# A change to a kernel

A Trainium2 kernel in raw Bass. Each change is traced through the code before it is run; then its result is given, and at the end why.

## The inputs

From the reference program:

~~~python
D_MODEL = 1024
BATCH = 1
SEQ = 512
DEPTH = 1
D_MIX = 2 * D_MODEL
D_CONV = D_MIX // 2
D_LRU = D_MIX - D_CONV
CONV_GROUPS = 8
LRU_HEADS = 8
LRU_HEAD_DIM = D_LRU // LRU_HEADS
CONV_KERNEL = 31
SHORT_CONV = 4
LRU_C = 8.0
D_IN = 3 * D_CONV + 2 * D_LRU
EPS = 1e-6
N_META = 16
GRID_W = 64
Q_BLOCK = 128
ROPE_THETA = 10000.0
MLA_HEADS = 4
Q_LORA = 256
KV_LORA = 128
NOPE_DIM = 128
ROPE_DIM = 64
V_DIM = 128
QK_DIM = NOPE_DIM + ROPE_DIM
GQA_HEADS = 4
GQA_KV_HEADS = 2
GQA_DIM = 128
AXIAL_HALF = GQA_DIM // 2
MLA_WIDTH = MLA_HEADS * V_DIM
GQA_WIDTH = GQA_HEADS * GQA_DIM
MIX_WIDTH = MLA_WIDTH + GQA_WIDTH
IN_SPLITS = (Q_LORA, KV_LORA, ROPE_DIM, GQA_HEADS * GQA_DIM, GQA_KV_HEADS * GQA_DIM, GQA_KV_HEADS * GQA_DIM)
IN_COLS = sum(IN_SPLITS)
IN_OFFSETS = tuple(int(o) for o in np.cumsum(IN_SPLITS)[:-1])
N_EXPERTS = 32
TOP_K = 4
D_FF = D_MODEL
SWIGLU_LIMIT = 7.0
SWIGLU_ALPHA = 1.702
RMS_EPS = 1e-6
LN_EPS = 1e-5
DEEPNORM_ALPHA = (2.0 * DEPTH) ** 0.25
def setup_inputs(seed=0):
    out = dict(first_inputs(seed))
    for name, value in second_inputs(seed + 1).items():
        if name != "x":
            out[name + "_2"] = value
    return out
def setup_inputs(seed=0):
    import zlib
    import numpy as np
    out = dict(_drawn_inputs(seed))
    spreads = {}
    factors = {'dw_b': 4.444,
     'cln_b': 6.888,
     'pw2_b': 3.803,
     'br': 8.0,
     'bi': 4.67,
     'g_q_a_2': 4.67,
     'g_q_gqa_2': 5.606,
     'g_k_gqa_2': 5.089,
     'b_router_2': 3.538,
     'b_gate_up_2': 8.0,
     'b_down_2': 6.41,
     'ln2_b_2': 2.853}
    for name, (base, spread) in spreads.items():
        noise = np.random.default_rng([zlib.crc32(name.encode()), seed]).standard_normal(out[name].shape)
        drawn = base * np.exp(spread * noise) if base else spread * noise
        out[name] = __import__('jax').numpy.asarray(drawn.astype(out[name].dtype))
    for name, factor in factors.items():
        out[name] = (out[name] * factor).astype(out[name].dtype)
    return out
~~~

## The kernel

This version passes the check below. Parts that the changes do not touch are left out, as marked.

~~~python
from contextlib import ExitStack
import math
import concourse.bass as bass
from concourse import mybir
F32 = mybir.dt.float32
F32R = mybir.dt.float32r
I32 = mybir.dt.int32
U32 = mybir.dt.uint32
ALU = mybir.AluOpType
ACT = mybir.ActivationFunctionType
AX = mybir.AxisListType
P = 128
# ... lines 13 to 24 left out
E = 32
TOPK = 4
# ... lines 27 to 30 left out
NONE = 4096.0
# ... lines 32 to 90 left out
def program(nc, a, out, h1_dram, y_dram):
    slot_rows = nc.dram_tensor("slot_rows", (P * BLOCKS, 2), F32, kind="Internal").ap()
    slot_blocks = slot_rows.rearrange("(p b) w -> p b w", b=BLOCKS)
    with ExitStack() as ctx:
        sems = {}
        def sig(name):
            if name not in sems:
                sems[name] = ctx.enter_context(nc.semaphore(name))
            return sems[name]
        def sb(name, shape, dt=F32):
            return ctx.enter_context(nc.sbuf_tensor(name, shape, dt))
        ps = ctx.enter_context(nc.psum_tensor("ps", [P, 8, 512], F32))
# ... lines 103 to 117 left out
        with nc.sbuf_tensor("arena_head", [P, R_FROM], F32):
            with nc.sbuf_tensor("arena_r", [P, R_TO - R_FROM], F32R) as arena_r:
# ... lines 120 to 251 left out
        gT = m3.take(T, of=arena_r)
# ... lines 253 to 267 left out
        gates = m3.take(TC, TOPK)
        dcur = m3.take(TC, 2)
        cum3 = m3.take(E)
        oh1 = gsig[:, 0, :].rearrange("p (t n) -> p t n", t=TC)
# ... lines 272 to 302 left out
        idx_first = sb("idx_first", [P, 2], I32)
        slot_first = sb("slot_first", [P, 2])
        idx_g, idx_s, gate_s = slots[:, 0:1].bitcast(I32), slots[:, 2:3].bitcast(I32), slots[:, 3:4]
        pair_rows = slots[:, 4:36].rearrange("p (j w) -> p j w", w=2)
# ... lines 307 to 507 left out
        def _(pool):
# ... lines 509 to 533 left out
            pool.wait_ge(sig("slots_made"), 2)
# ... lines 535 to 589 left out
            def store_pairs(lo, hi):
                for j in range(lo, hi):
                    nc.gpsimd.indirect_dma_start(out=slot_rows, out_offset=bass.IndirectOffsetOnAxis(row_at[:, j:j + 1], 0), in_=pair_rows[:, j, :],
                                                 in_offset=None, bounds_check=last_slot, oob_is_err=True).then_inc(sig("slots_stored"), 16)
            pool.wait_ge(sig("idx0_ready"), 1)
            gather(idx_first[:, 0:1])
            pool.wait_ge(sig("oh_ready"), 1)
# ... lines 597 to 611 left out
            pool.wait_ge(sig("slots_made"), 3)
            store_pairs(0, 2)
            pool.wait_ge(sig("idx0_ready"), 4)
            pool.wait_ge(sig("xt_ps"), 2)
            gather(idx_first[:, 1:2])
            store_pairs(2, 8)
            pool.wait_ge(sig("y_ready"), 1)
            pool.wait_ge(sig("idx0_ready"), 3)
# ... lines 620 to 655 left out
        def _(pe):
# ... lines 657 to 690 left out
                    for x_, w_ in ((0, 0), (0, 1), (1, 0)):
                        for dst, kk in keys:
                            i = mm(dst, mine[0][x_], mine[1][w_][:, kk], start=((x_, w_) == (0, 0)), stop=(hh >= HM and x_ == 1))
                    if hh < HM:
                        first, part = qpT[qt][-1] if hh >= qpT[qt][-1][0] else qpT[qt][0]
                        j = hh - first
                        for kr in (krT, krT_lo):
                            for dst, kk in keys:
                                i = mm(dst, part[:, j // 2, j % 2, :], kr[:, kk], start=False, stop=(kr is krT_lo))
                    i.then_inc(sig("scores_ps"), 1)
                def turn(u):
                    if u >= 1:
                        pe.wait_ge(sig("probT"), 2 * u)
                    pe.wait_ge(sig("prob"), u + 1)
                    for c in range(TC):
                        i = nc.tensor.transpose(ps[:, 4, c * P:(c + 1) * P], pr[:, u % 2, c * P:(c + 1) * P], IDENT)
                    i = nc.tensor.transpose(ps[0:META, 5, 0:P], pr[:, u % 2, T:L], IDENT)
                    i.then_inc(sig("probT_ps"), 1)
                def weigh(u):
                    hh, qt = UNITS[u]
                    pe.wait_ge(sig("probT"), 2 * (u + 1))
                    if u >= 2:
                        pe.wait_ge(sig("o_taken"), u - 1)
                    for c in range(LC):
                        r = rows_of(c)
                        if hh < HM:
                            val = vm[0:r, c, hh * P:(hh + 1) * P]
                        else:
                            val = zC[0:r, c, 256 + (hh - HM) // 2 * P:256 + ((hh - HM) // 2 + 1) * P]
                        i = mm(ps[:, 6 + u % 2, 0:P], pT[0:r, u % 2, c * P:(c + 1) * P], val, start=(c == 0), stop=(c == LC - 1))
                    i.then_inc(sig("o_ps"), 1)
                pe.wait_ge(sig("qk_lo"), LO_END)
                scores(0)
                scores(1)
                for u in range(len(UNITS)):
                    turn(u)
                    if u >= 1:
                        weigh(u - 1)
                    if u >= len(UNITS) - 2:
                        turn_o(u - len(UNITS) + 2)
                    if u + 2 < len(UNITS):
                        scores(u + 2)
                weigh(len(UNITS) - 1)
            def turn_o(t):
                pe.wait_ge(sig("o_norm"), 2 * (t + 1))
                for k in range(KD):
                    i = nc.tensor.transpose(ps[:, TURN_BANK[t] + k // 4, (k % 4) * P:(k % 4 + 1) * P], o_tok[:, t, k * P:(k + 1) * P], IDENT)
                i.then_inc(sig("oT_ps"), 1)
            def item_index(one, bank):
                for c in range(TC):
                    i = mm(ps[:, bank, 0:2], one[:, c, :], dcur[:, c, :], start=(c == 0), stop=(c == TC - 1))
                i.then_inc(sig("idx_ps"), 1)
            def turn(x, bank):
                for k in range(4):
                    i = nc.tensor.transpose(ps[:, bank, k * P:(k + 1) * P], x[:, k * P:(k + 1) * P], IDENT)
                return i
            def experts(pe):
                def running(lo, hi, lhs, cols, start, stop):
                    return mm(ps[:, 3 if lo < TC else 2, lo % TC * E:(lo % TC + hi - lo) * E], cst(lhs), cols, start=start, stop=stop)
                every = routed.rearrange("p t e -> p (t e)")
                pe.wait_ge(sig("masks"), TC)
                running(0, 3, "before", every[:, 0:3 * E], True, False)
                running(1, 3, "ones", every[:, 0:2 * E], False, False)
                running(2, 3, "ones", every[:, 0:E], False, True)
                running(3, 4, "ones", cum3, True, False)
                pe.wait_ge(sig("masks"), TC + 1)
                running(3, 4, "before", routed[:, 3, :], False, True).then_inc(sig("lists_ps"), 1)
                running(4, 5, "ones", cum3, True, False)
                running(4, 5, "ones", routed[:, 3, :], False, True).then_inc(sig("lists_ps"), 1)
                pe.wait_ge(sig("masks"), TC + 2)
                pe.wait_ge(sig("pads_zero"), 6)
                for c in range(TC):
                    i = nc.tensor.transpose(ps[:, 5, c * P:(c + 1) * P], gm4[:, c, :], IDENT)
                    if c < 2:
                        i.then_inc(sig(("hi_used", "lo_used")[c]), (SPLITS, SPLITS // 2)[c])
# ... lines 766 to 774 stand in the diff
                pe.wait_ge(sig("over_ready"), 2)
# ... lines 776 to 781 stand in the diff
                n_items = pe.value_load(nint[0:1, 0:1], min_val=E, max_val=E + 16)
                with pe.Fori(0, n_items) as i:
                    def product(c, banks, lhs, k, x_, w_, start, stop):
                        w = split[:, w_, c % SPLITS, :]
                        for q in range(2):
                            m = mm(ps[:, banks + q, :], lhs[:, x_, k, :], w[:, q * 512:(q + 1) * 512], start=start, stop=stop)
                        return m
                    def pair(p, banks, lhs, k, start, stop):
                        for n_ in range(2):
                            c = 2 * p + n_
                            pe.wait_ge(sig("hi_ready"), i * CHUNKS + (c + 1))
                            product(c, banks, lhs, k + n_, 0, 0, start and n_ == 0, False)
                            if p == 10 and n_ == 0:
                                pe.wait_ge(sig("at_lo"), i * 2 + 4)
                            product(c, banks, lhs, k + n_, 1, 0, False, False).then_inc(sig("hi_used"), 1)
                            if p == 9 and n_ == 0:
                                turns_within()
                        pe.wait_ge(sig("lo_ready"), i * PAIRS + (LEAD + p + 1))
                        product(2 * p, banks, lhs, k, 0, 1, False, False)
                        product(2 * p + 1, banks, lhs, k + 1, 0, 1, False, stop).then_inc(sig("lo_used"), 1)
                    def turns_within():
                        pe.wait_ge(sig("act_ready"), i * 2 + 2)
                        turn(actv[:, 512:1024], 6).then_inc(sig("at_ps"), 1)
                        pe.wait_ge(sig("gathered"), i * 16 + 32)
                        turn(xe[:, 0:512], 7).then_inc(sig("xt_ps"), 1)
                        turn(xe[:, 512:1024], 1).then_inc(sig("xt_ps"), 1)
                    pe.wait_ge(sig("xt_lo"), i * 2 + 2)
                    for half in range(2):
# ... lines 810 to 815 stand in the diff
                                    pe.wait_ge(sig("eo_ready"), i + 1)
                                for q in range(2):
                                    mm(ps[:, 2 * half + q, :], eo[:], bgu[:, half * D + q * 512:half * D + (q + 1) * 512], start=False, stop=False)
                            if half == 1 and p == 2:
                                pe.wait_ge(sig("act_ready"), i * 2 + 1)
                                turn(actv[:, 0:512], 6).then_inc(sig("at_ps"), 1)
                            pair(4 * half + p, 2 * half, xTs, 2 * p, p == 0, p == 3)
                    pe.wait_ge(sig("y_ready"), i + 1)
                    for p in range(4):
                        if p == 0:
                            pe.wait_ge(sig("at_lo"), i * 2 + 3)
                        if p == 2:
                            pe.wait_ge(sig("at_hi"), i * 2 + 2)
                        pair(8 + p, 4, aTs, 2 * p, p == 0, p == 3)
                def shares(t):
                    for q in range(2):
                        mm(ps[:, SUM_BANK[t] + q, :], gT[:, t * P:(t + 1) * P], bdown[:, q * 512:(q + 1) * 512], start=True, stop=False)
                def rows_so_far(t, lo, hi):
                    pe.wait_ge(sig(f"side{t}_in"), 16 * (2 * N_MOD // 4 + 1))
                    for q in range(lo, hi):
                        mm(ps[:, SUM_BANK[t] + q, :], IDENT, ybuf[t][:, q * 512:(q + 1) * 512], start=False, stop=False)
                def last_item(t, part):
                    for q in range(2):
                        i = mm(ps[:, SUM_BANK[t] + q, :], oh_last[:, t, :], y_last[part][:, q * 512:(q + 1) * 512], start=False, stop=(part == 1))
                    return i
                shares(0)
                rows_so_far(0, 0, 2)
                wait_alone(pe, sig("y_ready"), n_items + 1)
                pe.wait_ge(sig("oh_ready"), 3)
                last_item(0, 0)
                wait_alone(pe, sig("xt_lo"), n_items * 2 + 2)
                shares(1)
                rows_so_far(1, 0, 1)
                wait_alone(pe, sig("y_ready"), n_items + 2)
                last_item(0, 1).then_inc(sig("sum_ps"), 1)
                rows_so_far(1, 1, 2)
                for t in range(1, TC):
                    if t > 1:
                        shares(t)
                        rows_so_far(t, 0, 2)
                    last_item(t, 0)
                    last_item(t, 1).then_inc(sig("sum_ps"), 1)
            pe.wait_ge(sig("crep"), 1)
            for kk in range(KD):
                pe.wait_ge(sig("xsq"), kk + 1)
                mm(ps[:, 4, :], crep[:, 0, :], rep[:, kk % 2, :], start=(kk == 0), stop=(kk == KD - 1)).then_inc(sig("xsq_summed"), 1)
            pe.wait_ge(sig("const_in"), 16)
            def mod_columns(g):
                for m in range(KD):
                    if m % 2 == 0:
                        pe.wait_ge(sig("mod_used"), MOD_DONE[4 * g + 3] - 3 + m // 2)
                    i = mm(ps[:, 5 + g, m:m + 1], mod_acc[:, g * D + m * P:g * D + (m + 1) * P], ONE, start=True, stop=True)
                i.then_inc(sig("mod_cols"), 1)
            def first_products(part):
                w = first_tile.rearrange("p (k n) -> p k n", k=KD)
                for half in range(2):
                    for k in range(4 * part, 4 * part + 4):
                        if half == 0:
                            pe.wait_ge(sig("hT"), k + 1)
                        i = mm(ps[:, half, :], w[:, k, half * P:(half + 1) * P], hT[:, k, :], start=(k == 0), stop=(k == KD - 1))
                    if part == 1:
                        i.then_inc(sig("u_ready"), 1)
            mod_columns(0)
            pe.wait_ge(first_ready, 16)
            first_products(0)
            mod_columns(1)
            first_products(1)
            def split_tile(s):
                pe.wait_ge(sig("w_hi"), split_count(s))
                pe.wait_ge(sig("w_lo"), split_count(s))
                return split_parts(s)
            THREE = ((0, 0), (1, 0), (0, 1))
            def gate_rows(n):
                if n == 0:
                    pe.wait_ge(sig("crep"), KD + 1)
                wait_tile(pe, T_GATE + n)
# ... lines 892 to 1159 left out
        def _(act):
# ... lines 1161 to 1416 left out
                    act.wait_ge(sig("o_ps"), u - 1)
                A(pT[:, u % 2, 0:T], ps[:, 4, :], ACT.Copy).then_inc(sig("probT"), 1)
                A(pT[0:META, u % 2, T:LC * P], ps[0:META, 5, 0:P], ACT.Copy).then_inc(sig("probT"), 1)
            def mix_high(i):
                n, kk = i // 4, i % 4
                if kk == 0:
                    wait_tile(act, T_O + n)
                    mix_free(act, n)
                    if n == 3:
                        act.wait_ge(sig("w_lo"), N_SPLIT + 4)
                dst = mix_parts(n)[0]
                A(dst[:, kk * 512:(kk + 1) * 512], tile(T_O + n)[:, kk * 512:(kk + 1) * 512], ACT.Copy,
                  scale=ch("g_o", 4 * (n // 2) + kk)).then_inc(sig("w_hi"), 1)
            def o_scale(t):
                for g in range(2):
                    act.wait_ge(sig("o_taken"), 8 * t + 4 * g + 4)
                    st.link(A(o_junk, o_tok[:, t, g * 512:(g + 1) * 512].rearrange("p (a b) -> p a b", a=2), ACT.Square, accum_out=o_ss[:, 2 * t + g:2 * t + g + 1]))
                c_ = slice(2 * t, 2 * t + 2)
                st.link(A(o_ln[:, c_], o_ss[:, c_], ACT.Ln, scale=1.0 / 512, bias=cst("eps6")))
                A(o_rstd[:, c_], o_ln[:, c_], ACT.Exp, scale=-0.5).then_inc(sig("o_rstd"), 1)
            def oT_high(t):
                act.wait_ge(sig("oT_ps"), t + 1)
                for q in range(2):
                    A(oT[t][:, 0, 4 * q:4 * q + 4, :], ps[:, TURN_BANK[t] + q, :].rearrange("p (k n) -> p k n", k=4), ACT.Copy).then_inc(sig("oT"), 1)
            def h1_rstd(t):
                act.wait_ge(sig("ln_var"), t + 1)
                st.link(A(ln_ln[:, t:t + 1], bn_mv[:, t, 1:2], ACT.Ln, bias=cst("eps5")))
                A(ln_rstd[:, t:t + 1], ln_ln[:, t:t + 1], ACT.Exp, scale=-0.5).then_inc(sig("ln_rstd"), 1)
            def h1_out(t):
                act.wait_ge(sig("h1T_ps"), t + 1)
                for q in range(2):
                    A(h1T[:, t % 2, 4 * q:4 * q + 4, :], ps[:, OUT_BANK[t] + q, :].rearrange("p (k n) -> p k n", k=4), ACT.Copy).then_inc(sig("h1T"), 1)
            probs(0)
            for u in range(len(UNITS)):
                if u + 1 < len(UNITS):
                    probs(u + 1)
                turned(u)
                if 2 <= u < 10:
                    mix_high(u - 2)
                if u % 8 == 1 and u >= 9:
                    o_scale(u // 8 - 1)
                if u >= len(UNITS) - 2:
                    oT_high(u - len(UNITS) + 2)
            o_scale(TC - 1)
            oT_high(2)
            for i in range(8, 12):
                mix_high(i)
            oT_high(3)
            for i in range(12, 16):
                mix_high(i)
            act.wait_ge(sig("bgu_in"), 32)
            act.wait_ge(sig("pads_zero"), 5)
            A(bgu[:], bgu_raw, ACT.Copy).then_inc(sig("bgu_hi"), 1)
            act.wait_ge(sig("bias_in"), 48)
            A(bdown, bdown_raw, ACT.Copy).then_inc(sig("bgu_hi"), 1)
            h1_rstd(0)
            h1_rstd(1)
            h1_out(0)
            h1_rstd(2)
            h1_out(1)
            h1_out(2)
            h1_rstd(3)
            def gate_exp(t):
                act.wait_ge(sig("best"), t + 1)
                A(gates[:, t, :], v8[:, t, 0:TOPK], ACT.Exp, bias=nv0[:, t:t + 1], accum_out=gsum[:, t:t + 1]).then_inc(sig("gate_exp"), 1)
            for t in range(TC - 1):
                gate_exp(t)
            h1_out(3)
            gate_exp(TC - 1)
            act.wait_ge(sig("gate_exp"), TC)
            A(unused, ONE, ACT.Sigmoid)
            act.wait_ge(sig("turned_gates"), 1)
            A(gT, ps[:, 5, :], ACT.Copy).then_inc(sig("gT"), 1)
            def high(x, q, bank, signal):
                A(x[:, 0, 4 * q:4 * q + 4, :], ps[:, bank, :].rearrange("p (k n) -> p k n", k=4), ACT.Copy).then_inc(signal, 1)
            for q in range(2):
                act.wait_ge(sig("xt_ps"), q + 1)
                high(xTs, q, 7 - 6 * q, sig("xt_hi"))
            act.wait_ge(sig("list_ready"), 1)
            n_items = act.value_load(nint[0:1, 0:1], min_val=E, max_val=E + 16)
            def output(n):
                act.wait_ge(sig("lo_used"), n * PAIRS + SPLITS // 2)
                act.wait_ge(sig("slot_s_in"), n * 16 + 16)
                A(ysb, ps[:, 4:6, :].rearrange("p a b -> p (a b)"), ACT.Copy, scale=gate_s[:]).then_inc(sig("y_ready"), 1)
            with act.Fori(0, n_items) as i:
                def split_high(lo, hi):
                    for c in range(lo, hi):
                        if c % 2 == 0:
                            j = c // 2
                            act.wait_ge(tile_ready[j % SLOTS], i * 32 + 16 * (loads_before[j % SLOTS] + j // SLOTS + 1))
                        act.wait_ge(sig("hi_used"), i * CHUNKS + (c + 1))
                        if c % 2 == 0:
                            act.wait_ge(sig("lo_ready"), i * PAIRS + (c // 2 + 1))
                        A(split[:, 0, c % SPLITS, :], chunk(c), ACT.Copy).then_inc(sig("hi_ready"), 1)
                def sigmoid(half):
                    act.wait_ge(sig("lo_used"), i * PAIRS + (4 * (half + 1) + SPLITS // 2))
                    gu = ps[:, 2 * half:2 * half + 2, :].rearrange("p b (n o) -> p (b n) o", o=2)
                    A(glu[:, half, :], gu[:, :, 0], ACT.Relu, scale=-1.0, bias=top).then_inc(sig("glu_ready"), 1)
                    act.wait_ge(sig("glu_ready"), i * 2 + (half + 1))
                    A(gsig[:, half, :], glu[:, half, :], ACT.Sigmoid, scale=-SWALPHA, bias=sig_top).then_inc(sig("gsig_ready"), 1)
                split_high(0, 4)
                output(i)
                split_high(4, 12)
                sigmoid(0)
                split_high(12, 16)
                act.wait_ge(sig("at_ps"), i * 2 + 1)
                high(aTs, 0, 6, sig("at_hi"))
                split_high(16, 19)
                sigmoid(1)
                split_high(19, 22)
                act.wait_ge(sig("at_ps"), i * 2 + 2)
                high(aTs, 1, 6, sig("at_hi"))
                for q in range(2):
                    act.wait_ge(sig("xt_ps"), i * 2 + 3 + q)
                    high(xTs, q, 7 - 6 * q, sig("xt_hi"))
                split_high(22, 24)
            act.wait_ge(sig("lo_used"), n_items * PAIRS + SPLITS // 2)
            act.wait_ge(sig("slot_s_in"), n_items * 16 + 16)
            A(y_last[0], ps[:, 4:6, :].rearrange("p a b -> p (a b)"), ACT.Copy, scale=gate_s[:]).then_inc(sig("y_ready"), 1)
            nc.scalar.preload_act_table_set("natural_log_exp_and_others")
            def last_rstd(t):
                act.wait_ge(sig("ln_var"), TC + t + 1)
                st.link(A(ln_ln[:, t:t + 1], bn_mv[:, t, 1:2], ACT.Ln, bias=eps5y))
                A(ln_rstd[:, t:t + 1], ln_ln[:, t:t + 1], ACT.Exp, scale=-0.5).then_inc(sig("ln_rstd"), 1)
            for t in range(TC - 1):
                last_rstd(t)
                act.wait_ge(sig("ln2_vec"), t + 1)
                act.wait_ge(sig("ln_rstd"), TC + t + 1)
                A(ybuf[t], ybuf[t], ACT.Copy, scale=ln_rstd[:, t:t + 1]).then_inc(sig("ln2_normed"), 1)
            last_rstd(TC - 1)
        @block.vector
        def _(dve):
            V = nc.vector
            st = Steps(dve, sig("dve_step"))
            dve.wait_ge(sig("c_sig"), 1)
            V.tensor_tensor(c_act, ch("c", 0, 8), c_sig, ALU.mult).then_inc(sig("vectors"), 1)
            st.link(V.tensor_scalar(lam_neg, ch("lam", 0, 8), -1.0, None, ALU.mult))
            V.tensor_tensor(lam_abs, ch("lam", 0, 8), lam_neg, ALU.max).then_inc(sig("vectors"), 1)
            dve.wait_ge(sig("vectors"), 1)
            def mod_sum(i):
                g, c0 = i // 4, i // 4 * D
                dve.wait_ge(sig(f"side{i % 4}_in"), 32 * (i // 4 + 1))
                if i > 0:
                    dve.wait_ge(sig("mod_used"), MOD_DONE[i - 1])
                for kk in range(2):
                    k = 2 * (i % 4) + kk
                    src = mod_tile(i)[:, kk * D:(kk + 1) * D]
                    if k == 0:
                        st.link(V.tensor_scalar(mod_acc[:, c0:c0 + D], src, c_act[:, k:k + 1], None, ALU.mult))
                    elif k < KD - 1:
                        j = V.scalar_tensor_tensor(mod_acc[:, c0:c0 + D], src, c_act[:, k:k + 1], mod_acc[:, c0:c0 + D], ALU.mult, ALU.add)
                        if kk == 1:
                            j.then_inc(sig("mod_used"), 1)
                        else:
                            st.link(j)
                    else:
                        for q in range(4):
# ... lines 1574 to 1585 left out
            def rest_of(lo, hi):
                for k in range(lo, hi):
                    dve.wait_ge(sig("hT_hi"), k + 1)
                    V.tensor_tensor(hT_low[k], hT[:, k, :], hT_hi[k], ALU.subtract).then_inc(sig("hT_low"), 1)
# ... lines 1590 to 1643 left out
            def weights_low(s):
# ... lines 1645 to 1648 left out
                V.tensor_tensor(lo[:, c_], tile(ring_tile(s))[:, c_], hi[:, c_], ALU.subtract).then_inc(sig("w_lo"), 1)
            def lru_vec(j):
                r, ig, s, al = (lru[:, q, :] for q in range(4))
                dve.wait_ge(sig("logs"), j + 1)
                V.tensor_tensor(r, r, s, ALU.subtract).then_inc(sig("logd"), 1)
# ... lines 1654 to 1667 left out
            V.tensor_scalar(fill_i[:, :, 0], cst("tok", TC - 1, TC).to_broadcast([P, BLOCKS]), float(P), None,
                            ALU.add).then_inc(sig("slots_made"), 1)
            V.memset(fill[:, :, 1], 0.0).then_inc(sig("slots_made"), 1)
            for n in range(N_IN):
# ... lines 1672 to 1702 left out
                else:
# ... lines 1704 to 1710 left out
                    if n == 19:
                        dve.wait_ge(sig("mod_cols"), 3)
                        for k in range(KD):
                            V.tensor_tensor(vc[:, k, :], vc[:, k, :], ps[:, 4, :], ALU.subtract).then_inc(sig("v_pass"), 1)
# ... lines 1715 to 1722 left out
                        for k in range(KD):
                            dve.wait_ge(sig("v_act"), 2 * KD + k + 1)
                            V.tensor_tensor(vc_lo[k], vc[:, k, :], vc_hi[k], ALU.subtract).then_inc(sig("v_pass"), 1)
# ... lines 1726 to 1732 left out
            for k in range(4, KD):
                dve.wait_ge(sig("parts_hi"), k - 3)
                V.tensor_tensor(ylru_lo[k], ylru[:, k, :], ylru_hi[k], ALU.subtract).then_inc(sig("parts"), 1)
# ... lines 1736 to 1740 left out
            for n in range(N_PW2):
# ... lines 1742 to 1744 left out
                for m in (2 * n, 2 * n + 1):
                    dve.wait_ge(sig("parts_hi"), 4 + m + 1)
                    V.tensor_tensor(scs_lo[m], scs[:, m, :], scs_hi[m], ALU.subtract).then_inc(sig("parts"), 1)
                weights_low(n + 2)
            for k in range(4):
                dve.wait_ge(sig("parts_hi"), 4 + KD + k + 1)
                V.tensor_tensor(ylru_lo[k], ylru[:, k, :], ylru_hi[k], ALU.subtract).then_inc(sig("parts"), 1)
# ... lines 1752 to 1792 left out
            def norm_apply(i):
                t = ORDER[i]
                r = rows_of(t)
                for q in range(2):
                    c_ = slice(q * 512, (q + 1) * 512)
                    src = h_half[:, t, :] if q == 0 and t < TC else h[0:r, t, c_]
                    st.go(V.scalar_tensor_tensor(h[0:r, t, c_], src, bn_mv[0:r, t, 0:1], rows1[0:r, 1, c_], ALU.subtract, ALU.mult))
# ... lines 1800 to 1802 left out
            def h_low(i):
                t = ORDER[i]
                for q in range(2):
                    dve.wait_ge(sig("hT2"), max(2 * i + q + 1, 2))
                    V.tensor_tensor(hz[t][:, 1, 4 * q:4 * q + 4, :], turned_h(i, q), hz[t][:, 0, 4 * q:4 * q + 4, :], ALU.subtract).then_inc(sig("hT_lo"), 1)
# ... lines 1808 to 1845 left out
            def rotate(dst1, dst2, x1, x2_, cos, sin, t1, t2, signal=None):
                st.go(V.tensor_tensor(t1, x1, cos, ALU.mult))
                st.link(V.tensor_tensor(t2, x2_, sin, ALU.mult))
                st.link(V.tensor_tensor(dst1, t1, t2, ALU.subtract))
# ... lines 1850 to 1898 left out
            def lo_of(low_, ps_, high_):
                V.tensor_tensor(low_, ps_, high_, ALU.subtract).then_inc(sig("qk_lo"), 1)
# ... lines 1901 to 1909 left out
            def kg_low(t):
                r = rows_of(t)
                dve.wait_ge(sig("turned"), AT_C + t + 1)
                for g in range(2):
                    i = V.tensor_tensor(kgT_lo[g][:, t * P:t * P + r], ps[:, 2 + t % 2, g * P:g * P + r], kgT[:, g, t * P:t * P + r], ALU.subtract)
# ... lines 1915 to 1921 left out
            def qp_low(t):
                dve.wait_ge(sig("qkn"), QP_DONE[t])
                for first, part in qpT[t]:
                    lower = part[ROPE:P]
                    i = V.tensor_tensor(lower, rope_ps(t, first, part)[ROPE:P], lower, ALU.subtract)
                i.then_inc(sig("qk_lo"), 1)
            def rotate_qp(t):
# ... lines 1929 to 1940 left out
                st.link(V.tensor_tensor(dv[:, :, :, 0, :], both(t1), both(t2), ALU.subtract))
# ... lines 1942 to 2007 left out
            def mix_low(i):
# ... lines 2009 to 2014 left out
                V.scalar_tensor_tensor(lo[:, c_], tile(T_O + n)[:, c_], ch("g_o", 4 * (n // 2) + kk), hi[:, c_], ALU.mult, ALU.subtract).then_inc(sig("w_lo"), 1)
# ... lines 2016 to 2021 left out
            def oT_low(t):
                for q in range(2):
                    dve.wait_ge(sig("oT"), 2 * t + q + 1)
                    V.tensor_tensor(oT[t][:, 1, 4 * q:4 * q + 4, :], ps[:, TURN_BANK[t] + q, :].rearrange("p (k n) -> p k n", k=4),
                                    oT[t][:, 0, 4 * q:4 * q + 4, :], ALU.subtract).then_inc(sig("oT_lo"), 1)
# ... lines 2027 to 2046 left out
            V.tensor_tensor(bgu[E:2 * E, :], bgu_raw[E:2 * E, :], bgu[E:2 * E, :], ALU.subtract).then_inc(sig("bgu_lo"), 1)
            V.tensor_tensor(bdown[2 * E:3 * E, :], bdown_raw[2 * E:3 * E, :], bdown[2 * E:3 * E, :], ALU.subtract).then_inc(sig("bgu_lo"), 1)
            def h1_norm(t):
                dve.wait_ge(sig("o_used"), (2, 3, 4, 6)[t])
                for half in range(2):
                    c_ = slice(half * 512, (half + 1) * 512)
                    st.go(V.scalar_tensor_tensor(h1[:, t, c_], h[:, t, c_], ALPHA, ps[:, OUT_BANK[t] + half, :], ALU.mult, ALU.add))
                st.wait()
                for q in range(2):
                    st.go(V.bn_stats(bn_part[:, t, 6 * q:6 * q + 6], h1[:, t, q * 512:(q + 1) * 512]))
                st.wait()
                V.bn_aggr(bn_mv[:, t, :], bn_part[:, t, :]).then_inc(sig("ln_var"), 1)
                if t == 0:
                    dve.wait_ge(sig("ln_rows_in"), 32)
                dve.wait_ge(sig("ln_var"), t + 1)
                st.link(V.scalar_tensor_tensor(h1[:, t, :], h1[:, t, :], bn_mv[:, t, 0:1], ln_rows[:, 0, :], ALU.subtract, ALU.mult))
                dve.wait_ge(sig("ln_rstd"), t + 1)
                V.scalar_tensor_tensor(h1[:, t, :], h1[:, t, :], ln_rstd[:, t:t + 1], ln_rows[:, 1, :], ALU.mult, ALU.add).then_inc(sig("h1_ready"), 1)
            def spread(x, n):
                return x.rearrange("p (m o) -> p m o", o=1).to_broadcast([P, x.shape[1], n])
            def over_k(x, n):
                return x.rearrange("p (t k) e -> p t e k", t=n)
            def choose(t):
                k_ = slice(TOPK * t, TOPK * (t + 1))
                dve.wait_ge(sig("logits_ps"), t + 1)
                st.link(V.tensor_tensor(logit[:, t, :], ps[:, OUT_BANK[t], 0:E], qk_rows[:, 2 * P:2 * P + E], ALU.add))
                st.link(V.max(v8[:, t, :], logit[:, t, :]))
                V.tensor_scalar(nv0[:, t:t + 1], v8[:, t, 0:1], -1.0, None, ALU.mult).then_inc(sig("best"), 1)
                st.link(V.max_index(i8[:, t, :], v8[:, t, :], logit[:, t, :]))
                st.link(V.tensor_copy(if4[:, k_], i8[:, t, 0:TOPK]))
                st.link(V.tensor_tensor(mk[:, k_, :], cst("iota", 0, E).rearrange("p (o e) -> p o e", o=1).to_broadcast([P, TOPK, E]),
                                        spread(if4[:, k_], E), ALU.is_equal))
                V.tensor_reduce(routed[:, t:t + 1, :], over_k(mk[:, k_, :], 1), AX.X, ALU.add).then_inc(sig("masks"), 1)
            def gates_of(lo, hi):
                n, k_ = hi - lo, slice(TOPK * lo, TOPK * hi)
                dve.wait_ge(sig("gate_exp"), hi)
                st.link(V.reciprocal(gsum[:, lo:hi], gsum[:, lo:hi]))
                st.link(V.scalar_tensor_tensor(gates[:, lo:hi, :], gates[:, lo:hi, :], 1.0 / ALPHA, spread(gsum[:, lo:hi], TOPK), ALU.mult, ALU.mult))
                st.link(V.tensor_tensor(mkt[:, k_, :], mk[:, k_, :], spread(gates[:, lo:hi, :].rearrange("p t k -> p (t k)"), E), ALU.mult))
                st.link(V.tensor_reduce(gmat[:, lo:hi, :], over_k(mkt[:, k_, :], n), AX.X, ALU.add))
                return V.tensor_copy(gm4[:, lo:hi, E:3 * E].rearrange("p t (o e) -> p t o e", o=2),
                                     gmat[:, lo:hi, :].rearrange("p t (o e) -> p t o e", o=1).to_broadcast([P, n, 2, E]))
            def one_hot(dst, expert):
                V.tensor_tensor(dst, cst("iota").rearrange("p (o e) -> p o e", o=1).to_broadcast([P, TC, P]),
                                posm[:, :, expert:expert + 1].to_broadcast([P, TC, P]), ALU.is_equal).then_inc(sig("oh_ready"), 1)
            def low(x, q, bank, signal):
                V.tensor_tensor(x[:, 1, 4 * q:4 * q + 4, :], ps[:, bank, :].rearrange("p (k n) -> p k n", k=4),
                                x[:, 0, 4 * q:4 * q + 4, :], ALU.subtract).then_inc(signal, 1)
            for t in range(TC - 1):
                h1_norm(t)
            dve.wait_ge(sig("o_used"), 5)
            choose(0)
            h1_norm(TC - 1)
            for t in range(1, TC - 1):
                choose(t)
            dve.wait_ge(sig("masks"), TC - 1)
            st.link(V.tensor_tensor(cum3, routed[:, 0, :], routed[:, 1, :], ALU.add))
            V.tensor_tensor(cum3, cum3, routed[:, 2, :], ALU.add).then_inc(sig("masks"), 1)
            st.go(gates_of(0, TC - 1))
            st.go(V.tensor_scalar(dcur[:, :, 0], cst("tok"), -NONE, None, ALU.add))
            st.go(V.tensor_scalar(spare, cst("tok", TC - 1, TC), float(P), None, ALU.add))
            st.go(V.tensor_copy(pair_rows_i[:, :, 0].rearrange("p (t k) -> p t k", t=TC), spread(cst("tok"), TOPK)))
            st.go(V.memset(top, LIMIT))
            st.go(V.memset(eps5y, EPS_LN2 / ALPHA ** 2))
            st.link(V.tensor_scalar(over_b, cst("over_t"), 1.0 / P, NONE / P, ALU.mult, ALU.add))
            st.go(V.scalar_tensor_tensor(over_b, cst("over_e"), 4.0, over_b, ALU.mult, ALU.add))
            st.go(V.memset(sig_top, SWALPHA * LIMIT))
            st.go(V.tensor_copy(eint[0:1, 0:E], cst("iota", 0, E)[0:1, :]))
            st.go(V.tensor_scalar(bint[0:1, 0:E], cst("iota", 0, E)[0:1, :], 4.0, None, ALU.mult))
            V.memset(glu[:, 0, 0:1], 0.0).then_inc(sig("lin_ready"), 2)
            V.memset(glu[:, 1, 0:1], 0.0).then_inc(sig("at_lo"), 2)
            both_rows(V.tensor_tensor, 0)
            V.memset(mark[:, 1:2], 0.0).then_inc(sig("lo_ready"), LEAD)
            st.wait()
            choose(TC - 1)
            gates_of(TC - 1, TC).then_inc(sig("masks"), 1)
            dve.wait_ge(sig("masks"), TC + 2)
            st.go(V.tensor_copy(dcur[:, :, 1], gm4[:, :, 0]))
            dve.wait_ge(sig("lists_ps"), 1)
# ... lines 2126 to 2132 stand in the diff
            dve.wait_ge(sig("idx_ps"), 1)
# ... lines 2134 to 2148 stand in the diff
            st.link(V.tensor_tensor(ftmp, feq, over_b, ALU.mult))
# ... lines 2150 to 2158 stand in the diff
            dve.wait_ge(sig("lin_ready"), 2)
            dve.wait_ge(sig("at_lo"), 2)
            dve.wait_ge(sig("list_ready"), 1)
            n_items = dve.value_load(nint[0:1, 0:1], min_val=E, max_val=E + 16)
            with dve.Fori(0, n_items) as i:
                def split_low(p):
                    s_ = slice(2 * p % SPLITS, 2 * p % SPLITS + 2)
                    dve.wait_ge(sig("hi_ready"), i * CHUNKS + (2 * p + 2))
                    dve.wait_ge(sig("lo_used"), i * PAIRS + (p + 1))
                    V.tensor_tensor(split[:, 1, s_, :].rearrange("p a b -> p (a b)"), chunk_pair(p),
                                    split[:, 0, s_, :].rearrange("p a b -> p (a b)"), ALU.subtract).then_inc(sig("lo_ready"), 1)
                def clip_linear(half):
                    dve.wait_ge(sig("glu_ready"), i * 2 + (half + 1))
                    gu = ps[:, 2 * half:2 * half + 2, :].rearrange("p b (n o) -> p (b n) o", o=2)
                    V.tensor_scalar(actv[:, half * 512:(half + 1) * 512], gu[:, :, 1], LIMIT, -LIMIT, ALU.min, ALU.max)
                def gate_part(half):
                    gu = ps[:, 2 * half:2 * half + 2, :].rearrange("p b (n o) -> p (b n) o", o=2)
                    dve.wait_ge(sig("gsig_ready"), i * 2 + (half + 1))
                    V.scalar_tensor_tensor(gsig[:, half, :], gu[:, :, 0], LIMIT, gsig[:, half, :], ALU.min, ALU.mult).then_inc(sig("lin_ready"), 1)
                def activation(half):
                    a_ = actv[:, half * 512:(half + 1) * 512]
                    dve.wait_ge(sig("lin_ready"), i * 2 + (half + 3))
                    V.scalar_tensor_tensor(a_, a_, 1.0, gsig[:, half, :], ALU.add, ALU.mult).then_inc(sig("act_ready"), 1)
                for p in range(4):
                    split_low(p)
                split_low(4)
                split_low(5)
                clip_linear(0)
                gate_part(0)
                activation(0)
                split_low(6)
                split_low(7)
                dve.wait_ge(sig("at_hi"), i * 2 + 1)
                low(aTs, 0, 6, sig("at_lo"))
                split_low(8)
                clip_linear(1)
                gate_part(1)
                activation(1)
                split_low(9)
                dve.wait_ge(sig("at_hi"), i * 2 + 2)
                low(aTs, 1, 6, sig("at_lo"))
                split_low(10)
                split_low(11)
                for q in range(2):
                    dve.wait_ge(sig("xt_hi"), i * 2 + 3 + q)
                    low(xTs, q, 7 - 6 * q, sig("xt_lo"))
            dve.wait_ge(sig("ln_rows_in"), 64)
            wait_alone(dve, sig("slot_s_in"), n_items * 16 + 16)
            st.link(V.tensor_copy(last_rows, idx_s))
            for t in range(TC):
                i = V.tensor_scalar(oh_last[:, t, :], cst("iota"), float(t * P), last_rows, ALU.add, ALU.is_equal)
            i.then_inc(sig("oh_ready"), 1)
            wait_alone(dve, sig("y_ready"), n_items + 1)
            V.scalar_tensor_tensor(y_last[1], ps[:, 4:6, :].rearrange("p a b -> p (a b)"), gate_s[:], y_last[0], ALU.mult, ALU.subtract).then_inc(sig("y_ready"), 1)
            def last_stats(t):
                dve.wait_ge(sig("sum_ps"), t + 1)
                for q in range(2):
                    st.go(V.bn_stats(bn_part[:, t, 6 * q:6 * q + 6], ps[:, SUM_BANK[t] + q, :]))
                st.wait()
                V.bn_aggr(bn_mv[:, t, :], bn_part[:, t, :]).then_inc(sig("ln_var"), 1)
            def last_gain(t):
                sums = ps[:, SUM_BANK[t]:SUM_BANK[t] + 2, :].rearrange("p a b -> p (a b)")
                dve.wait_ge(sig("ln_var"), TC + t + 1)
                V.scalar_tensor_tensor(ybuf[t], sums, bn_mv[:, t, 0:1], ln_rows[:, 0, :], ALU.subtract, ALU.mult).then_inc(sig("ln2_vec"), 1)
            for t in range(TC):
                last_stats(t)
                last_gain(t)
            x = ybuf[TC - 1]
            dve.wait_ge(sig("ln2_vec"), TC)
            dve.wait_ge(sig("ln_rstd"), 2 * TC)
            for q in range(2):
                c_ = slice(q * 512, (q + 1) * 512)
                V.scalar_tensor_tensor(x[:, c_], x[:, c_], ln_rstd[:, TC - 1:TC], ln_rows[:, 1, c_], ALU.mult, ALU.add).then_inc(sig("ln2_vec"), 1)
def _chunks(v):
    return v.reshape(-1, P).T
# ... lines 2234 to 2243 left out
def _constants():
# ... lines 2245 to 2256 left out
    put("over_t", (np.tile([1, 2, 3], E) * P - NONE)[None, :])
    t, k = np.divmod(np.arange(16), TOPK)
    put("dst", k[None, :] * T + t[None, :] * P + p[:, None] - NONE)
# ... lines 2260 to 2305 left out
~~~

## The check

Each version is built for the chip and then run in the instruction-level simulator with its race detector on. The run must end, and the outputs must be finite and agree with the reference within bounds. A version can fail by a data race, a semaphore race, a deadlock, NaN or inf, wrong values, a read of memory that it has not written, or a refusal by the build. The simulator fills memory that was never written with NaN and refuses most reads of bytes that still belong to an earlier tile. The race detector takes semaphore waits and drains, with what follows from them, as order. Queue order serves between TensorE's matmuls and transposes, except in the row-tile case below; on another engine it does not order a compute instruction's write after an earlier compute instruction's read, whatever the distance. It also counts as data races, when nothing orders them, two engines on one PSUM bank and 32-partition quadrant, reads included; two matmuls from different row tiles of one tiling mode into one bank and quadrant; and two Pool instructions in which different Q7 cores both read or both write the same 16 partitions, the cores being counted from each operand's start partition. A wait on an engine's compute instruction covers its earlier compute instructions. Most reads of SBUF or PSUM bytes last written under another tensor's name are refused, padding included.

## Change 1, to the kernel above

~~~diff
--- before.py
+++ after.py
@@ -766,9 +766,7 @@
                 i.then_inc(sig("turned_gates"), 1)
                 pe.wait_ge(sig("oh_ready"), 1)
                 item_index(oh, 7)
-                pe.wait_ge(sig("oh_ready"), 2)
-                item_index(oh1, 1)
-                pe.wait_ge(sig("idx0_ready"), 4)
+                pe.wait_ge(sig("idx0_ready"), 3)
                 pe.wait_ge(sig("gathered"), 16)
                 turn(xe[:, 0:512], 7).then_inc(sig("xt_ps"), 1)
                 turn(xe[:, 512:1024], 1).then_inc(sig("xt_ps"), 1)
@@ -776,6 +774,8 @@
                 for q in range(2):
                     i = mm(ps[:, 3, q * E:(q + 1) * E], evb[0:E, q, :], cst("ident", 0, E, E), start=True, stop=True)
                 i.then_inc(sig("lists_ps"), 1)
+                pe.wait_ge(sig("oh_ready"), 2)
+                item_index(oh1, 6)
                 pe.wait_ge(sig("gT"), 2)
                 pe.wait_ge(sig("bgu_lo"), 2)
                 pe.wait_ge(sig("list_ready"), 1)
@@ -810,6 +810,7 @@
                         pe.wait_ge(sig("lin_ready"), i * 2 + (half + 1))
                         if half == 1:
                             pe.wait_ge(sig("list_ready"), 3)
+                            pe.wait_ge(sig("idx0_ready"), 4)
                         for p in range(4):
                             if p == 1:
                                 if half == 0:
@@ -2126,7 +2127,6 @@
             st.link(V.scalar_tensor_tensor(posm.rearrange("p t e -> p (t e)"), ps[:, 3, 0:TC * E], 1.0, routed.rearrange("p t e -> p (t e)"), ALU.add, ALU.mult))
             st.link(V.tensor_scalar(posm, posm, -1.0, None, ALU.add))
             one_hot(oh, 0)
-            one_hot(oh1, 1)
             dve.wait_ge(sig("lists_ps"), 2)
             for t in range(3):
                 st.go(V.tensor_scalar(flags[:, :, t], ps[:, 2, 0:E], float(P * (t + 1)), None, ALU.is_gt))
@@ -2134,15 +2134,11 @@
             V.tensor_scalar(idx_first[:, 0:1], ps[:, 7, 0:1], NONE, None, ALU.add).then_inc(sig("idx0_ready"), 1)
             V.tensor_scalar(slot_first[:, 0:1].bitcast(I32), ps[:, 7, 0:1], NONE, spare, ALU.add, ALU.min).then_inc(sig("idx0_ready"), 1)
             V.tensor_copy(slot_first[:, 1:2], ps[:, 7, 1:2]).then_inc(sig("idx0_ready"), 1)
+            V.tensor_copy(pair_rows[:, :, 1], gates.rearrange("p t k -> p (t k)")).then_inc(sig("slots_made"), 1)
             st.wait()
             fl = flags.rearrange("p e t -> p (e t)")
             st.link(V.tensor_tensor_scan(fsum, cst("ones", 0, 96), fl, 0.0, ALU.mult, ALU.add))
             V.tensor_scalar(nint[0:1, :], fsum[0:1, 95:96], float(E), None, ALU.add).then_inc(sig("list_ready"), 1)
-            V.tensor_copy(pair_rows[:, :, 1], gates.rearrange("p t k -> p (t k)")).then_inc(sig("slots_made"), 1)
-            dve.wait_ge(sig("gT"), 1)
-            V.tensor_tensor(gT[E:2 * E, :], ps[E:2 * E, 5, :], gT[E:2 * E, :], ALU.subtract).then_inc(sig("gT"), 1)
-            dve.wait_ge(sig("idx_ps"), 2)
-            V.tensor_scalar(idx_first[:, 1:2], ps[:, 1, 0:1], NONE, None, ALU.add).then_inc(sig("idx0_ready"), 1)
             st.link(V.scalar_tensor_tensor(feq, fsum, cst("part1"), fl, ALU.is_equal, ALU.mult))
             st.link(V.tensor_tensor(ftmp, feq, cst("over_e"), ALU.mult))
             st.link(V.tensor_reduce(ev, ftmp, AX.X, ALU.add))
@@ -2150,9 +2146,14 @@
             st.link(V.tensor_reduce(bv, ftmp, AX.X, ALU.add))
             for q, x in enumerate((ev, bv)):
                 V.tensor_scalar(evb[:, q, :], cst("ones"), x, None, ALU.mult).then_inc(sig("over_ready"), 1)
+            one_hot(oh1, 1)
+            dve.wait_ge(sig("gT"), 1)
+            V.tensor_tensor(gT[E:2 * E, :], ps[E:2 * E, 5, :], gT[E:2 * E, :], ALU.subtract).then_inc(sig("gT"), 1)
             for q in range(2):
                 dve.wait_ge(sig("xt_hi"), q + 1)
                 low(xTs, q, 7 - 6 * q, sig("xt_lo"))
+            dve.wait_ge(sig("idx_ps"), 2)
+            V.tensor_scalar(idx_first[:, 1:2], ps[:, 6, 0:1], NONE, None, ALU.add).then_inc(sig("idx0_ready"), 1)
             dve.wait_ge(sig("lists_ps"), 3)
             V.tensor_copy(eint[0:1, E:], ps[0:1, 3, 0:E]).then_inc(sig("list_ready"), 1)
             V.tensor_copy(bint[0:1, E:], ps[0:1, 3, E:2 * E]).then_inc(sig("list_ready"), 1)
~~~

### Trace

1. Hunks in order.
- H1, PE: removes `oh_ready` 2 and `item_index(oh1, 1)`; the wait before the turns of `xe` into banks 7 and 1 goes from `idx0_ready` 4 to 3.
- H2, PE: `oh_ready` 2 and `item_index(oh1, 6)` follow the `evb` matmuls; bank 6, `idx_ps`.
- H3, PE loop: adds `idx0_ready` 4 at `half == 1`.
- H4, DVE: removes the early `one_hot(oh1, 1)`.
- H5, DVE: the `pair_rows` copy (`slots_made` 3) moves before `st.wait()`; the `gT` subtract and the `idx_first[:, 1:2]` write leave.
- H6, DVE: `one_hot(oh1, 1)` and the `gT` subtract follow `evb`; the `idx_first[:, 1:2]` write follows `low`, reading bank 6.

2. Counts. `idx0_ready` has three increments after `idx_ps` 1 and the fourth after `idx_ps` 2. `oh_ready` runs `oh` 1, `oh1` 2, `oh_last` 3. `idx_ps` is 1 for bank 7 and 2 for bank 6. `gT` is ACT 1, DVE 2. Each value still names the same instruction as before.

3. Is there a cycle? PE order: `oh_ready` 1, index, `idx0_ready` 3, `gathered` 16, turns (`xt_ps` 1, 2), `over_ready` 2, `lists_ps` 3, `oh_ready` 2, index (`idx_ps` 2), `gT` 2. DVE order: `idx0_ready` 1 to 3, `slots_made` 3, `list_ready` 1, `over_ready`, `oh_ready` 2, `gT`, `xt_hi` waits, `idx_ps` 2, `lists_ps` 3. `gathered` 16 needs only `idx0_ready` 1 on Pool. `xt_hi` needs `xt_ps`, which needs `idx0_ready` 3. `idx_ps` 2 needs `over_ready` 2 and `oh_ready` 2, both issued before the DVE waits. Pool's `idx0_ready` 4 needs nothing from Pool beyond the first gather; Pool lines 597 to 611 are left out. No cycle shows.

4. Banks 7 and 1. The DVE's three reads of `ps[:, 7, 0:2]` are increments 1 to 3, so `pe.wait_ge(sig("idx0_ready"), 3)` orders the transpose into bank 7 after them. Bank 1 loses its index write and its DVE read, so the fourth increment is not needed there.

5. Bank 6, new write. In the printed lines the earlier readers are DVE reads in attention and, if `OUT_BANK` or `TURN_BANK` includes 6, `h1_norm`, `choose`, `oT_low` and ACT's `oT_high`, `h1_out`. `oh_ready` 2 is a DVE increment later than all the DVE reads. For ACT: that `one_hot` follows `dve.wait_ge(sig("gate_exp"), hi)` with hi = TC, and `gate_exp(TC - 1)` comes after `h1_out(3)` on ACT. Both are covered. At that time ACT reads banks 5, 7 and 1 only.

6. Bank 6, next write. The DVE reads `ps[:, 6, 0:1]` after `idx_ps` 2. PE next writes bank 6 in `turn(actv[:, 0:512], 6)` at `half == 1, p == 2`, i = 0. H3's `idx0_ready` 4 precedes it. For i = 1 up to the last trip the value stays 4 and the wait passes at once. Bank 6 holds no open group: `item_index` ends with `stop=(c == TC - 1)`.

7. `oh1` aliases `gsig[:, 0, :]`. Can ACT's `sigmoid(0)` overwrite it before PE reads it? At i = 0 it waits `lo_used` ≥ 4 + SPLITS//2; SPLITS//2 is the pre-increment, and the other 4 come from loop matmuls issued after `item_index(oh1, 6)`. The Trainium skill, "PSUM — Partial Sum Buffer", states that matmuls complete in program order, so the read is finished. The write of `oh1` only moved later on the DVE and is still awaited by `oh_ready` 2.

8. The `pair_rows` copy. It reads `gates`, written in `gates_of(TC - 1, TC)`, which ends in `masks` TC + 2; `dve.wait_ge(sig("masks"), TC + 2)` precedes the copy. Column 0 was written under `st.go` and waited by the earlier `st.wait()`. Its neighbours touch `idx_first` and `slot_first`, separate tensors. Pool's `slots_made` 3 now arrives before the scan and `nint`; does `store_pairs` need those? It reads `pair_rows` and `row_at`; the writer of `row_at` is left out. No printed DVE line between the old and new position writes it.

9. Removed DVE waits before `feq`. `fsum` is linked by `st.link`; `flags` is closed by `st.wait()`. `evb` formerly followed `gT` 1 and `idx_ps` 2; its placement is left out. PE's write to bank 3 still follows `over_ready` 2, later than the `posm` read.

10. `gT` subtract. It reads bank 5 after `gT` 1, so not alongside ACT's copy. PE's `gT` 2 wait stands before the loop writes banks 4 and 5. `low` reads banks 7 and 1 after `xt_hi`.

11. Second gather. `idx_first[:, 1:2]` is read after `idx0_ready` 4, and `xe` is rewritten after `xt_ps` 2. PE awaits it at `gathered` 32 in `turns_within`, i = 0.

12. No fault was found in the printed lines. The riskiest new access is the DVE read of bank 6 against the loop's transpose, closed by `pe.wait_ge(sig("idx0_ready"), 4)`. The forecast is a pass.

Verdict before the run: it passes the check (chance of passing: 85 in 100).

### Result

The version failed with a data race.

~~~text
PsumBankConflict: PSUM bank conflict (core 0): Activation READ(ps) and the earlier DVE READ(ps) both use PSUM bank 5, partitions 32-63, and nothing orders them: the earlier instruction is DVE instruction #977 and engine Activation is only synchronized with DVE instructions through #968.
Prior Instruction I-7954 : DVE TensorTensor wait:S[gT]>=1 out=[dt.float32r@arena_r_set+836688:[[25504, 32], [1, 512]]] in=[dt.float32@ps_set+133632:[[4096, 32], [1, 512]], dt.float32r@arena_r_set+836688:[[25504, 32], [1, 512]]] op=AluOpType.subtract  update:S[gT]++1
Current Instruction I-5769 : ACT Activation wait:S[slot_s_in]>=R[Activation_tmp_5766] out=[dt.float32@arena_set+1024:[[29760, 128], [1, 1024]]] in=[dt.float32@ps_set+2048:[[4096, 128], [1, 1024]], 0, dt.float32@slots_set+3:[[36, 128], [1, 1]], 0] func=ActivationFunctionType.Copy  update:S[y_ready]++1
~~~

## Trying a fix

The message names two unordered reads of PSUM bank 5, partitions 32-63. The DVE side, #977, is the `gT` subtract, which waits for `gT` 1. The Activation side is `output(0)`, the scaled copy of `ps[:, 4:6, :]` into `ysb`; at i = 0 its `lo_used` count comes from the gate transposes alone. Before the change, PE awaited `idx0_ready` 4, issued after the subtract, before the transposes that raise `xt_ps`, so ACT's `xt_ps` waits covered it. H1 lowered that wait to 3 and H6 moved the subtract behind `evb`; ACT is now synchronized only through #968. Step 10 checked ACT's earlier copy, not this read. A repair can order `output(0)` after the subtract. A wait for `gT` 2 inside `output` does so and keeps both moves.

~~~diff
--- before.py
+++ after.py
@@ -1499,4 +1499,5 @@
                 act.wait_ge(sig("lo_used"), n * PAIRS + SPLITS // 2)
                 act.wait_ge(sig("slot_s_in"), n * 16 + 16)
+                act.wait_ge(sig("gT"), 2)
                 A(ysb, ps[:, 4:6, :].rearrange("p a b -> p (a b)"), ACT.Copy, scale=gate_s[:]).then_inc(sig("y_ready"), 1)
             with act.Fori(0, n_items) as i:
~~~

`gT` reaches 2 only with ACT's copy and the DVE subtract, so the wait puts the bank 5 read in `output(0)` after #977. The subtract needs nothing that ACT does after `gT` 1, so no cycle arises, and later trips pass at once. The remaining risk is another order that `idx0_ready` 4 used to carry through `xt_ps`, likely in a left-out Pool line or an aliased tensor; none shows in the printed lines. Chance of passing: 84 in 100.

The patched version passed the check.

The passing run confirms that waiting for `gT` 2 closes the race, and the check found no second fault; the patched version was not run on a chip. It is a cure: `output(0)` gives up its overlap with the DVE lines from `feq` through the subtract, an overlap that the kernel before the change did not have with the subtract. Later trips find the count already met. Both moves stay.

## Why change 1 failed

The Trainium skill, "PSUM — Partial Sum Buffer", forbids two engines to use one bank and quadrant at once, reads included. Before the change, the fourth `idx0_ready` increment, passed on through PE, kept these reads apart. By that page a chip raises `PSUM_COLLISION` and readers mostly get wrong data when the reads overlap, here into `gT` and `ysb`; the failing version was not run on a chip.

The trace in hindsight. Step 10 is incomplete, though its sentences hold as they stand: "It reads bank 5 after `gT` 1, so not alongside ACT's copy. PE's `gT` 2 wait stands before the loop writes banks 4 and 5." It took bank 5 to have no further reader. Step 7 had itself identified the pre-increment `SPLITS//2`, and at n = 0 `output(n)` asks no more of `lo_used` than that, so PE's `gT` 2 wait does not reach it through `lo_used`. Its other wait, for `slot_s_in`, is raised by lines that are left out; the message shows that it does not order the read after the subtract either.

Step 4 closed with "the fourth increment is not needed there". That holds for bank 1, but the wait also carried order to ACT. Step 5's "At that time ACT reads banks 5, 7 and 1 only" is false: `output(0)` could already read banks 4 and 5 then. Step 12 named another access as the riskiest, the DVE read of bank 6; that one was closed.

To carry over. When a PSUM read moves later or a wait value is lowered, list every other engine's access to that bank and quadrant, reads and first loop trips met by pre-increments included, and check which of them were ordered only through the old wait.
